# A change to a kernel

A Trainium2 kernel in Tile. Each change is traced through the code before it is run; then its result is given, and at the end why.

## The inputs

From the reference program:

~~~python
D_MODEL = 1024
BATCH = 1
SEQ = 1024
DEPTH = 1
HEAD_DIM = 64
D_ATTN = D_MODEL // 2
D_RWKV = D_MODEL - D_ATTN
D_MIX = D_ATTN + D_RWKV
N_ATTN_HEADS = D_ATTN // HEAD_DIM
N_RWKV_HEADS = D_RWKV // HEAD_DIM
DILATED_BRANCHES = ((128, 1), (512, 4), (2048, 16))
Q_BLOCK = 128
LORA_DECAY = 32
LORA_AAA = 32
LORA_MV = 32
LORA_GATE = 96
D_FF = 4 * D_MODEL
NORM_EPS = 1e-6
GN_EPS = 64e-5
N_SHIFT = 3 * D_RWKV + LORA_DECAY + LORA_AAA + LORA_GATE
N_COLS_FIRST = 3 * D_ATTN + N_SHIFT
N_COLS_REST = N_COLS_FIRST + LORA_MV
kernel_name = "hybrid_dilated_attn_rwkv7_sandwich"
_drawn_inputs = setup_inputs
def setup_inputs(seed: int = 0) -> dict:
    key = jax.random.key(seed)
    ks = iter(jax.random.split(key, 40))
    f32 = jnp.float32
    nrm = lambda shape, scale: jax.random.normal(next(ks), shape, f32) * scale
    gain = lambda shape: 1.0 + nrm(shape, 0.05)
    L1 = DEPTH - 1
    return {
        "x": nrm((BATCH, SEQ, D_MODEL), 1.0),
        "norm_mix_pre": gain((DEPTH, D_MODEL)),
        "norm_mix_post": gain((DEPTH, D_MODEL)),
        "norm_ffn_pre": gain((DEPTH, D_MODEL)),
        "norm_ffn_post": gain((DEPTH, D_MODEL)),
        "w_in_first": nrm((D_MODEL, N_COLS_FIRST), D_MODEL ** -0.5),
        "w_in_rest": nrm((L1, D_MODEL, N_COLS_REST), D_MODEL ** -0.5),
        "mu_shift": jax.random.uniform(next(ks), (DEPTH, N_SHIFT), f32),
        "mu_shift_mv": jax.random.uniform(next(ks), (L1, LORA_MV), f32),
        "attn_out_gain": gain((DEPTH, D_ATTN)),
        "decay_w0": jax.random.uniform(next(ks), (DEPTH, D_RWKV), f32, -5.0, 0.0),
        "decay_up": nrm((DEPTH, LORA_DECAY, D_RWKV), 0.5 * LORA_DECAY ** -0.5),
        "aaa_a0": nrm((DEPTH, D_RWKV), 0.1),
        "aaa_up": nrm((DEPTH, LORA_AAA, D_RWKV), 0.5 * LORA_AAA ** -0.5),
        "mv_v0": nrm((L1, D_RWKV), 0.5),
        "mv_up": nrm((L1, LORA_MV, D_RWKV), 0.5 * LORA_MV ** -0.5),
        "gate_up": nrm((DEPTH, LORA_GATE, D_RWKV), LORA_GATE ** -0.5),
        "k_k": 0.85 + nrm((DEPTH, D_RWKV), 0.1),
        "k_a": 1.0 + nrm((DEPTH, D_RWKV), 0.1),
        "r_k": nrm((DEPTH, N_RWKV_HEADS, HEAD_DIM), 0.1),
        "gn_w": gain((DEPTH, D_RWKV)),
        "gn_b": nrm((DEPTH, D_RWKV), 0.02),
        "w_out": nrm((DEPTH, D_MIX, D_MODEL), D_MIX ** -0.5),
        "w_ffn_up": nrm((DEPTH, D_MODEL, D_FF), D_MODEL ** -0.5),
        "w_ffn_down": nrm((DEPTH, D_FF, D_MODEL), D_FF ** -0.5),
    }
def setup_inputs(seed=0):
    import zlib
    import numpy as np
    out = dict(_drawn_inputs(seed))
    spreads = {}
    factors = {'decay_up': 5.252, 'aaa_a0': 3.836, 'gn_w': 3.302, 'gn_b': 8.0}
    for name, (base, spread) in spreads.items():
        noise = np.random.default_rng([zlib.crc32(name.encode()), seed]).standard_normal(out[name].shape)
        drawn = base * np.exp(spread * noise) if base else spread * noise
        out[name] = __import__('jax').numpy.asarray(drawn.astype(out[name].dtype))
    for name, factor in factors.items():
        out[name] = (out[name] * factor).astype(out[name].dtype)
    return out
~~~

## The kernel

This version passes the check below. Parts that the changes do not touch are left out, as marked.

~~~python
# ... lines 1 to 4 stand in the diff
from concourse import mybir
F32 = mybir.dt.float32
F32R = mybir.dt.float32r
I32 = mybir.dt.int32
AF = mybir.ActivationFunctionType
OP = mybir.AluOpType
AX = mybir.AxisListType
PSUM = bass.MemoryType.PSUM
DRAM = bass.MemoryType.DRAM
P = 128
S = 1024
D = 1024
KB = D // P
NH = 8
DH = 64
CH = 64
DFF = 4 * D
NORM_EPS = 1e-6
GN_EPS = 64e-5
MAGIC = 0x5F3759DF
DECAY = 0.5 * math.exp(-0.5)
NEG = 1e30
XG = (0, 1, 0, 1, 1, 0, 1, 0)
# ... lines 28 to 34 stand in the diff
    dbg = dbg or {}
    def mm(o, lhsT, rhs, start=True, stop=True):
        return PE.matmul(o, lhsT, rhs, start=start, stop=stop, skip_group_check=True)
    def mm3(o, lh, ll, rh, rl, start, stop):
        mm(o, lh, rh, start, False)
        mm(o, ll, rh, False, False)
        mm(o, lh, rl, False, stop)
    with (
        tc.tile_pool(name="const", bufs=1) as cp,
        tc.tile_pool(name="stage", bufs=2) as stg,
        tc.tile_pool(name="small", bufs=2) as sm,
        tc.tile_pool(name="psum", bufs=2, space=PSUM) as ps,
        tc.tile_pool(name="dram", bufs=1, space=DRAM) as dp,
    ):
        c = cp.tile([P, CC_N], F32, name="cst")
# ... lines 50 to 56 stand in the diff
            m = sm.tile([P, 64], F32, name=f"rsm_{nm}", tag="rsm" + tg)[:p, :n]
            V.tensor_scalar(ti, xin.bitcast(I32), 1, None, op0=OP.logical_shift_right)
            V.tensor_scalar(y.bitcast(I32), ti, -1, MAGIC, op0=OP.mult, op1=OP.add)
            for _ in range(3):
                V.tensor_tensor(m, y, y, OP.mult)
                V.scalar_tensor_tensor(m, m, -0.5, xin, OP.mult, OP.mult)
                V.scalar_tensor_tensor(y, m, 1.5, y, OP.add, OP.mult)
# ... lines 64 to 67 left out
        def rstd1(y, ssum, nm):
            sq_, v_, m = (sm.tile([P, 1], F32, name=f"r1{c_}_{nm}", tag="r1" + c_, bufs=4) for c_ in "svm")
            A.activation(sq_, ssum, AF.Sqrt, scale=1.0 / D, bias=eps)
            V.tensor_scalar(v_, ssum, -0.5 / D, -0.5 * NORM_EPS, op0=OP.mult, op1=OP.add)
            V.reciprocal(y, sq_)
            V.tensor_tensor(m, y, y, OP.mult)
            V.tensor_tensor(m, m, v_, OP.mult)
            V.scalar_tensor_tensor(y, m, 1.5, y, OP.add, OP.mult)
        r_d = dp.tile([S, 512], F32, name="r_d")
        a_d = dp.tile([S, 512], F32, name="a_d")
        g_d = dp.tile([S, 512], F32, name="g_d")
# ... lines 79 to 84 stand in the diff
        hpool = left.__enter__()
        hT = hpool.tile([P, 2, KB, S], F32R, name="hT", tag="big")
        ev_ctx = tc.tile_pool(name="ev", bufs=2)
        evp = ev_ctx.__enter__()
        def gcopy(dst, src):
            G.tensor_scalar(dst, src, 1.0, 0.0, op0=OP.mult, op1=OP.add)
        def load_w(src, nm):
            raw = stg.tile([P, KB, P], F32, name=f"wr_{nm}", tag="wr")
            nc.sync.dma_start(raw, src)
            hi = stg.tile([P, KB, P], F32R, name=f"wh_{nm}", tag="wh")
            lo = stg.tile([P, KB, P], F32R, name=f"wl_{nm}", tag="wl")
            A.activation(hi, raw, AF.Copy)
            return raw, hi, lo
        wslab = lambda i: win[i].rearrange("p (k m) -> p k m", k=KB)
        def proj_mm(nm, hf, hi, lo):
            pz = ps.tile([P, 512], F32, name=f"z_{nm}_{hf}", tag="z")
            ts = slice(hf * 512, hf * 512 + 512)
            for k in range(KB):
                mm3(pz, hi[:, k, :], lo[:, k, :], hT[:, 0, k, ts], hT[:, 1, k, ts], k == 0, k == KB - 1)
            return pz
        def proj(nm, blk, evac):
            raw, hi, lo = load_w(wslab(blk), nm)
# ... lines 107 to 114 left out
        with tc.tile_pool(name="xin", bufs=1, side="right") as xp:
# ... lines 116 to 118 left out
            one = l0.tile([1, P], F32, name="one")
# ... lines 120 to 124 left out
            def norm_x(t):
                xt, tt = xs[t], slice(t * P, (t + 1) * P)
                sq = xp.tile([P, D], mybir.dt.bfloat16, name=f"xsq{t}", tag="sq")
# ... lines 128 to 136 left out
                for q in range(2):
                    tag = ("w", "w") if t % 2 == 0 else ("a", "b")
                    pt = ps.tile([P, 4, P], F32, name=f"xT{t}_{q}", tag=tag[q], bufs=2 if tag[q] == "w" else 1)
# ... lines 140 to 238 left out
        ka2 = cp.tile([P, 8], F32, name="ka2")
        V.tensor_scalar(ka2[:, 0:4], pr[:, PC_KA:PC_KA + 4], 0.5, None, op0=OP.mult)
        V.tensor_scalar(ka2[:, 4:8], pr[:, PC_KA:PC_KA + 4], -0.5, 1.0, op0=OP.mult, op1=OP.add)
        mk32 = cp.tile([P, 64], I32, name="mk32")
        V.tensor_copy(mk32, c[:, CC_MK32:CC_MK32 + 64])
        with tc.tile_pool(name="lora", bufs=1, side="right") as lp:
# ... lines 245 to 260 left out
            V.scalar_tensor_tensor(sg[0:32], z2[:, 0:S], pr[0:32, PC_MUL + 1:PC_MUL + 2], sg[0:32], OP.mult, OP.add)
            A.activation(sg[0:32], sg[0:32], AF.Tanh, scale=0.5)
            A.activation(sg[64:128], zl[64:128], AF.Tanh, scale=0.5)
            V.tensor_scalar(sg[0:32], sg[0:32], 0.5, 0.5, op0=OP.mult, op1=OP.add)
            V.tensor_scalar(sg[64:128], sg[64:128], 0.5, 0.5, op0=OP.mult, op1=OP.add)
            sgh = lp.tile([P, S], F32R, name="sgh")
            sgl = lp.tile([P, S], F32R, name="sgl")
            A.activation(sgh, sg, AF.Copy)
            V.tensor_tensor(sgl, sg, sgh.bitcast(F32), OP.subtract)
            for t in range(8):
                pg = ps.tile([P, 512], F32, name=f"g{t}", tag="w")
                tt = slice(t * P, (t + 1) * P)
                mm3(pg, sgh[:, tt], sgl[:, tt], gh, gl, True, True)
                go = lp.tile([P, 512], F32, name=f"go{t}", tag="go", bufs=2)
                A.activation(go, pg, AF.Copy)
                nc.scalar.dma_start(g_d[t * P:(t + 1) * P, :], go)
        l0_ctx.__exit__(None, None, None)
        rk_ctx = tc.tile_pool(name="rwkv", bufs=1, side="right")
        rp = rk_ctx.__enter__()
        def d_full(d, h):
            v = d[h * 8:h * 8 + 8]
            return bass.AP(tensor=v.tensor, offset=v.offset, ap=[[64, 64], [4160, 8], [1, 64]])
# ... lines 283 to 400 stand in the diff
                V.tensor_tensor(t, Gt[:, i, i + 1:].unsqueeze(1).to_broadcast([64, nj, nk]),
# ... lines 402 to 516 stand in the diff
                zt_ = evp.tile([P, 512], F32, name=f"ev_{nm}_{hf}", tag="ev", bufs=3)
                if shift:
                    zb = evp.tile([P, 513], F32, name=f"eb_{nm}_{hf}", tag="eb")
                    if hf == 0:
                        G.memset(zb[:, 0:1], 0.0)
                    else:
                        gcopy(zb[:, 0:1], last[0][:, 512:513])
                    last[0] = zb
                    A.activation(zb[:, 1:513], pz, AF.Copy, scale=pr[:, PC_MU + i:PC_MU + i + 1])
                    A.activation(zt_, pz, AF.Copy, scale=mu1[:, i:i + 1])
# ... lines 527 to 552 stand in the diff
        evp = ev_ctx.__enter__()
        w2_ctx = tc.tile_pool(name="w2", bufs=4, side="right")
        w2p = w2_ctx.__enter__()
        at_ctx = tc.tile_pool(name="attn", bufs=2, side="right")
        ap_ = at_ctx.__enter__()
        stripT = ap_.tile([P, S], F32, name="stripT", bufs=1)
        nc.sync.dma_start(stripT, strip)
        def attn_pair(p):
            QS, KH, KL = [], [], []
            for h in range(2):
                qr = ap_.tile([P, S], F32, name=f"qr{p}_{h}", tag="raw")
                for d in range(2):
                    nc.sync.dma_start(qr[own[d]], zs_d[12 + p, h * 64:h * 64 + 64, :])
                qs = ap_.tile([P, S], F32R, name=f"qs{p}_{h}", tag="qs")
                G.tensor_scalar(qs, qr, -0.125, 0.0, op0=OP.mult, op1=OP.add)
                V.scalar_tensor_tensor(qs[64:128], qr[64:128], -0.125, qs[64:128].bitcast(F32), OP.mult, OP.subtract)
                QS.append(qs)
            for h in range(2):
                kr = ap_.tile([P, S], F32, name=f"kr{p}_{h}", tag="raw")
                for d in range(2):
                    nc.sync.dma_start(kr[own[d]], zs_d[16 + p, h * 64:h * 64 + 64, :])
# ... lines 574 to 582 left out
            for q in range(2):
                pt = ps.tile([P, 4, P], F32, name=f"vt{p}_{q}", tag="y", bufs=1)
# ... lines 585 to 590 left out
            def av(po, i, ii, PTs):
# ... lines 592 to 594 left out
            for qg in range(2):
                po = ps.tile([P, 4, P], F32, name=f"po{p}_{qg}", tag="b", bufs=1)
                for ii in range(4):
# ... lines 598 to 600 left out
                    for h in range(2):
# ... lines 602 to 604 left out
                        for k in range(nbk):
                            lo, hi = 512 * k, min(w, 512 * k + 512)
# ... lines 607 to 616 left out
                        for k in range(nbk):
                            nb_ = min(4, i + 1 - 4 * k)
                            pt = ps.tile([P, 4, P], F32, name=f"pT{p}_{i}_{h}_{k}", tag="ac"[k], bufs=1)
# ... lines 620 to 632 left out
                pt = ps.tile([P, 4, P], F32, name=f"pot{p}_{qg}", tag="y", bufs=1)
                for ii in range(4):
                    PE.transpose(pt[:, ii], oT[:, ii], ident)
                V.reciprocal(rden[:, 4 * qg:4 * qg + 4], den[:, 4 * qg:4 * qg + 4])
                ao = ap_.tile([P, 4, 2, 64], F32, name=f"ao{p}_{qg}", tag="oT", bufs=1)
                V.tensor_tensor(ao.rearrange("p t h c -> p (t h) c"), pt.rearrange("p t (h c) -> p (t h) c", h=2),
                                rden[:, 4 * qg:4 * qg + 4].rearrange("p t h -> p (t h)").unsqueeze(2).to_broadcast([P, 8, 64]), OP.mult)
# ... lines 640 to 642 left out
        def load_wo(k, pool, tag):
# ... lines 644 to 646 left out
            if k < 4:
                ga = pr[:, PC_GATT + k:PC_GATT + k + 1]
                A.activation(w[:, 0], raw, AF.Copy, scale=ga)
                V.scalar_tensor_tensor(w[:, 1], raw, ga, w[:, 0].bitcast(F32), OP.mult, OP.subtract)
            else:
                A.activation(w[:, 0], raw, AF.Copy)
                G.tensor_tensor(w[:, 1], raw, w[:, 0].bitcast(F32), OP.subtract)
        for p in range(3):
# ... lines 655 to 661 stand in the diff
                load_wo(3 + 2 * p, w2p, "w2")
        ev_ctx.__exit__(None, None, None)
        left.__exit__(None, None, None)
        if "R" in dbg:
            nc.sync.dma_start(dbg["R"], r_d)
        mix_ctx = tc.tile_pool(name="mix", bufs=2)
# ... lines 668 to 671 left out
        nc.sync.dma_start(gpM, grow[1:2, :].to_broadcast([P, D]))
        gF = mp.tile([P, D], F32, name="gF", bufs=1)
        nc.sync.dma_start(gF, grow[2:3, :].to_broadcast([P, D]))
        BF = mybir.dt.bfloat16
        sa = cp.tile([P, 2, 8], F32, name="sa")
        def half_t(t, m, g, tag):
            pt = ps.tile([P, 4, P], F32, name=f"mxt{g}{t}", tag=tag, bufs=2 if tag in "zw" else 1)
            for j in range(4):
                PE.transpose(pt[:, j], m[:, j * P:(j + 1) * P], ident)
            mx = stg.tile([P, 2, 4, P], F32R, name=f"mx{g}{t}", tag="wh" if g == "r" else "wl")
            A.activation(mx[:, 0], pt, AF.Copy)
# ... lines 683 to 688 left out
        def half_a(t, tag):
# ... lines 690 to 692 left out
            s_ = sa[:, 0, t:t + 1]
# ... lines 694 to 704 left out
        def mix_x1(t, pm, y=None):
            tt = slice(t * P, (t + 1) * P)
            xt = mp.tile([P, D], F32, name=f"xr{t}", tag="xr", bufs=1)
            nc.sync.dma_start(xt, x[tt, :])
            st = sm.tile([P, 8], F32, name=f"st{t}", tag="st", bufs=4)
            jm = mp.tile([P, 512], BF, name=f"jm{t}", tag="jm", bufs=1)
            if y is None:
                y = mp.tile([P, D], F32, name=f"y{t}", tag="y")
                src = pm
            else:
                src = [y[:, n * 512:n * 512 + 512] for n in range(2)]
# ... lines 716 to 734 left out
        def mix_h2(t, yg):
            tt = slice(t * P, (t + 1) * P)
            for q in range(2):
                pt = ps.tile([P, 4, P], F32, name=f"h2t{t}_{q}", tag="cy"[q], bufs=1)
# ... lines 739 to 744 left out
        with tc.high_priority(offset=PRI[3]):
# ... lines 746 to 800 left out
        with tc.tile_pool(name="ffn", bufs=1) as fp:
# ... lines 802 to 804 left out
            for fb in range(NFB):
                FB = BL[fb]
                us, ws = [], []
                for j in range(FB):
                    cb = sum(BL[:fb]) + j
                    hi, lo = early[cb] if cb in early else up_w(cb)
                    u = fp.tile([P, 2, S], F32R, name=f"u{cb}", tag="u", bufs=4)
                    for hf in range(2):
                        ts = slice(hf * 512, hf * 512 + 512)
# ... lines 814 to 827 left out
                for t in range(8):
                    tt = slice(t * P, (t + 1) * P)
                    for n in range(2):
# ... lines 831 to 838 left out
                        if fb == NFB - 1:
                            if n == 0:
                                xt = stg.tile([P, D], F32, name=f"xf{t}", tag="wr")
                                nc.sync.dma_start(xt, x_d[tt, :])
                                st = sm.tile([P, 8], F32, name=f"sf{t}", tag="st", bufs=4)
# ... lines 844 to 855 left out
def host_layout(inp):
    f = lambda n: np.asarray(inp[n])
    t = {}
    t["x"] = f("x")[0]
    par = np.zeros((P, PC_N), np.float32)
    cb = lambda v: v.reshape(-1, P).T
# ... lines 862 to 869 left out
    par[:, PC_A0:PC_A0 + 4] = cb(f("aaa_a0")[0])
    par[:, PC_KK:PC_KK + 4] = cb(f("k_k")[0])
    par[:, PC_KA:PC_KA + 4] = cb(f("k_a")[0])
    par[:, PC_RK:PC_RK + 4] = cb(f("r_k")[0].reshape(-1))
    t["par"] = par
    cst = np.zeros((P, CC_N), np.float32)
# ... lines 876 to 883 stand in the diff
    cst[:, CC_MK32:CC_MK32 + 64] = np.tile(m32, (2, 1))
    d = np.arange(P)[:, None] + 896 - np.arange(1024)[None, :]
    cnt = ((d >= 0) & (d <= 128)) * 1.0 + ((d >= 0) & (d <= 512) & (d % 4 == 0)) + ((d >= 0) & (d % 16 == 0))
    t["strip"] = np.where(cnt > 0, -np.log(np.maximum(cnt, 1)), NEG).astype(np.float32)
    t["cst"] = cst
    w = f("w_in_first")
    tile_w = lambda m: m.reshape(KB, P, -1, P).transpose(2, 1, 0, 3).reshape(-1, P, KB * P)
    blocks = [tile_w(w[:, 3072:3200]), tile_w(np.tile(w[:, 3200:3232], (1, 4))), tile_w(w[:, 1536:3072]), tile_w(w[:, :1536])]
    t["win"] = np.ascontiguousarray(np.concatenate(blocks, 0))
    t["wup_lora"] = np.ascontiguousarray(np.stack([f("decay_up")[0], f("aaa_up")[0]], 1))
    t["gup"] = f("gate_up")[0]
    t["gnwb"] = np.concatenate([f("gn_w"), f("gn_b")], 0)
    t["grow"] = np.concatenate([f("norm_mix_pre"), f("norm_mix_post"), f("norm_ffn_pre"), f("norm_ffn_post")], 0)
    t["wout"] = f("w_out")[0]
    t["wup"] = np.ascontiguousarray(tile_w(f("w_ffn_up")[0]))
    t["wdown"] = f("w_ffn_down")[0]
    return t
_INS = ["x", "par", "cst", "strip", "win", "wup_lora", "gup", "gnwb", "grow", "wout", "wup", "wdown"]
def kernel(**inputs):
    import concourse.bacc as _bacc
    from concourse.bass_utils import run_bass_kernel_spmd as _run
# ... lines 905 to 907 left out
    for name in _INS:
        a = np.ascontiguousarray(t[name])
        arrays[f"in_{name}_dram"] = a
        args.append(nc.dram_tensor(f"in_{name}_dram", a.shape, mybir.dt.from_np(a.dtype), kind="ExternalInput").ap())
    args.append(nc.dram_tensor("out_0_dram", (S, D), F32, kind="ExternalOutput").ap())
# ... lines 913 to 916 left out
~~~

## The check

Each version is built for the chip and then run in the instruction-level simulator with its race detector on. The run must end, and the outputs must be finite and agree with the reference within bounds. A version can fail by a data race, a semaphore race, a deadlock, NaN or inf, wrong values, a read of memory that it has not written, or a refusal by the build. The simulator fills memory that was never written with NaN and refuses most reads of bytes that still belong to an earlier tile. Tile gives a tile its slot at its first write; tiles of one tag take their slots in the order in which the code first writes them, while other ready work may be reordered; a deadlock over slots is found when the kernel is built.

## Change 1, to the kernel above

~~~diff
--- before.py
+++ after.py
@@ -1,4 +1,5 @@
 import math
+from contextlib import nullcontext
 import numpy as np
 import concourse.bass as bass
 import concourse.tile as tile
@@ -28,7 +29,7 @@
 PRI = (300, 600, 3500, 2500)
 PC_GPRE, PC_GFFN, PC_GATT, PC_MU, PC_MUL = 0, 8, 16, 20, 32
 PC_W0, PC_A0, PC_KK, PC_KA, PC_RK, PC_N = 34, 38, 42, 46, 50, 54
-CC_ID, CC_BONE, CC_MASK, CC_MK32, CC_N = 0, 128, 130, 322, 386
+CC_ID, CC_BONE, CC_MASK, CC_MK32, CC_N = 0, 128, 130, 258, 322
 def hybrid_kernel(tc, x, par, cst, strip, win, wup_lora, gup, gnwb, grow, wout, wup, wdown, out, dbg=None):
     nc = tc.nc
     PE, V, A, G = nc.tensor, nc.vector, nc.scalar, nc.gpsimd
@@ -50,7 +51,7 @@
         pr = cp.tile([P, PC_N], F32, name="par")
         ident = c[:, CC_ID:CC_ID + 128]
         bone = c[:, CC_BONE:CC_BONE + 2]
-        mask = c[:, CC_MASK:CC_MASK + 192].rearrange("p (a t) -> p a t", a=3)
+        mask = c[:, CC_MASK:CC_MASK + 128].rearrange("p (a t) -> p a t", a=2)
         def rsqrt(y, xin, n, nm, tg=""):
             p = xin.shape[0]
             ti = sm.tile([P, 64], I32, name=f"rsi_{nm}", tag="rsi" + tg)[:p, :n]
@@ -79,6 +80,10 @@
         x_d = dp.tile([S, D], F32, name="x_d")
         t_d = dp.tile([2, 512, S], F32, name="t_d")
         zs_d = dp.tile([24, P, S], F32, name="zs_d")
+        ar_d = dp.tile([8, P, 2, 4, P], F32, name="ar_d")
+        bk_d = dp.tile([8, P, 2, 4, P], F32, name="bk_d")
+        v_d = dp.tile([S, 512], F32, name="v_d")
+        vc_d = dp.tile([S, 512], F32, name="vc_d")
         n_d = [dp.tile([16, 4160], F32, name=f"n_d{i}") for i in range(3)]
         z_d = [dp.tile([16, 4160], F32, name=f"z_d{i}") for i in range(3)]
         left = tc.tile_pool(name="hT", bufs=1)
@@ -283,118 +288,127 @@
         def d_blk(d):
             v = d[0:16]
             return bass.AP(tensor=v.tensor, offset=v.offset, ap=[[1040, 64], [64, 16], [1, 16]])
-        NC8 = 8
-        NBUF = 2
         own = (slice(0, 64), slice(64, 128))
-        def names(B, qt):
-            nm = f"{B}_{qt}"
-            def t5(name, tag=None, bufs=1):
-                return rp.tile([P, 512], F32, name=f"{name}_{nm}", tag=tag or name, bufs=bufs)
-            def t8(name, tag=None, bufs=1):
-                return rp.tile([P, NC8, 64], F32, name=f"{name}_{nm}", tag=tag or name, bufs=bufs)
-            def bank(name, tag, shape=(P, NC8, 64), bufs=1):
-                return ps.tile(list(shape), F32, name=f"{name}_{nm}", tag=tag, bufs=bufs)
-            return nm, slice(qt * 256, qt * 256 + 256), slice(2 * B * P, 2 * (B + 1) * P), t5, t8, bank
-        c3 = lambda ap: ap.rearrange("p (c t) -> p c t", c=NC8)
+        lo, hi = own
         fl = lambda ap: ap.rearrange("p a t -> p (a t)")
-        two = lambda ap: ap.rearrange("p (a t) -> p a t", a=2)
-        rows = lambda d: d.rearrange("(a p) t -> p a t", p=P)
-        slabs = lambda i, ts: zs_d[i:i + 2, :, ts].rearrange("a p t -> p a t")
-        halves = [slice(0, 256), slice(256, 512)]
-        def stage_a(B, qt):
-            nm, ts, bs, t5, t8, bank = names(B, qt)
-            col = lambda base, a: pr[:, base + 2 * B + a:base + 2 * B + a + 1]
-            cum, k_, tha, r_ = t5("cum"), t5("kz"), t5("tha"), t5("rz")
-            nc.sync.dma_start(two(cum), rows(t_d[0, bs, ts]))
-            nc.sync.dma_start(two(k_), slabs(4 + 2 * B, ts))
-            nc.sync.dma_start(two(tha), rows(t_d[1, bs, ts]))
-            nc.sync.dma_start(two(r_), slabs(2 * B, ts))
-            Pt = rp.tile([P, NC8, 65], F32, name=f"P_{nm}", tag="P")
-            G.memset(Pt[:, :, 0:1], 1.0)
-            A.activation(Pt[:, :, 1:65], c3(cum), AF.Exp, scale=-DECAY)
-            A.activation(cum, cum, AF.Exp, scale=DECAY)
-            Pi = cum
-            Pc = sm.tile([P, NC8], F32, name=f"Pc_{nm}", tag="Pc", bufs=4)
-            G.tensor_scalar(Pc, Pt[:, :, 64], 1.0, 0.0, op0=OP.mult, op1=OP.add)
-            sq = t5("sq")
-            for a, hv in enumerate(halves):
-                A.activation(sq[:, hv], k_[:, hv], AF.Square, scale=col(PC_KK, a))
-            pst = bank("pst", "a", (P, 512))
-            for t in range(4):
-                mm(pst[:, 2 * t:2 * t + 2], sq[:, t * P:(t + 1) * P], bone)
-            n1 = sm.tile([P, 8], F32, name=f"n1_{nm}", tag="n1")
-            n2 = sm.tile([P, 8], F32, name=f"n2_{nm}", tag="n2")
-            V.tensor_scalar(n1, pst[:, 0:8], 1e-24, None, op0=OP.max)
-            rsqrt(n2, n1, 8, f"kk{nm}", "k")
-            nb = t5("nb", "sq")
-            V.tensor_copy(nb.rearrange("p (a c) -> p a c", c=64), n2.unsqueeze(2).to_broadcast([P, 8, 64]))
-            pn = bank("pn", "a", (P, 512))
-            for t in range(4):
-                PE.transpose(pn[:, t * P:(t + 1) * P], nb[:, t * P:(t + 1) * P], ident)
-            kk = t5("kk")
-            for a, hv in enumerate(halves):
-                V.scalar_tensor_tensor(kk[:, hv], k_[:, hv], col(PC_KK, a), pn[:, hv], OP.mult, OP.mult)
-            AM = rp.tile([P, NC8, 3, 64], F32, name=f"AM_{nm}", tag="AM", bufs=3)
-            K3 = rp.tile([P, NC8, 3, 64], F32, name=f"K3_{nm}", tag="K3")
-            G.tensor_tensor(AM[:, :, 1, :], c3(r_), Pt[:, :, 1:65], OP.mult)
-            V.tensor_tensor(AM[0:64, :, 0, :], c3(kk)[0:64], Pt[0:64, :, 0:64], OP.mult)
-            G.tensor_tensor(AM[64:128, :, 2, :], c3(kk)[64:128], Pt[64:128, :, 0:64], OP.mult)
-            b2 = t5("b2", "sq")
-            V.scalar_tensor_tensor(b2, tha, 1.0, kk, OP.add, OP.mult)
-            V.tensor_tensor(K3[0:64, :, 0, :], c3(b2)[0:64], c3(Pi)[0:64], OP.mult)
-            V.tensor_tensor(K3[64:128, :, 2, :], c3(b2)[64:128], c3(Pi)[64:128], OP.mult)
-            km = tha
-            for a, hv in enumerate(halves):
-                b = 2 * B + a
-                V.tensor_scalar(km[:, hv], tha[:, hv], ka2[:, b:b + 1], ka2[:, 4 + b:5 + b], op0=OP.mult, op1=OP.add)
-            V.tensor_tensor(km, km, k_, OP.mult)
-            V.tensor_tensor(K3[:, :, 1, :], c3(km), c3(Pi), OP.mult)
-            RBK = rp.tile([P, 2, NC8, 64], F32, name=f"RBK_{nm}", tag="RBK", bufs=3)
-            N = t8("N", bufs=2)
-            mb = lambda i, sl: mask[sl, i:i + 1, :].to_broadcast([sl.stop - sl.start, 4, 64])
-            lo, hi, al = own[0], own[1], slice(0, 128)
-            for g in range(2):
-                cs = slice(4 * g, 4 * g + 4)
-                p0, p1 = (ps.tile([P, 4, P], F32, name=f"p{h}_{nm}_{g}", tag="w") for h in range(2))
-                for i in range(4):
-                    cc = 4 * g + i
-                    mm(p0[:, i], fl(K3[lo, cc, 0:2]), fl(AM[lo, cc, 0:2]))
-                    mm(p1[:, i], fl(K3[hi, cc, 1:3]), fl(AM[hi, cc, 1:3]))
-                V.tensor_tensor(N[lo, cs], p0[lo, :, 0:64], mb(2, lo), OP.mult)
-                V.tensor_tensor(N[hi, cs], p1[hi, :, 64:128], mb(2, hi), OP.mult)
-                V.tensor_tensor(AM[hi, cs, 0, :], p0[hi, :, 0:64], mb(1, hi), OP.mult)
-                V.tensor_tensor(AM[lo, cs, 2, :], p1[lo, :, 64:128], mb(1, lo), OP.mult)
-                V.tensor_tensor(RBK[:, 0, cs], p0[:, :, 64:128], mb(0, al), OP.mult)
-                V.tensor_tensor(RBK[:, 1, cs], p1[:, :, 0:64], mb(0, al), OP.mult)
-            nd = n_d[(4 * B + qt) % 3]
+        c8 = lambda ap: ap.rearrange("p (c t) -> p c t", t=64)
+        bc = lambda ap, n: ap.unsqueeze(2).to_broadcast([ap.shape[0], ap.shape[1], n])
+        PcL = rp.tile([64, 16, 4, 2], F32, name="PcL")
+        BON = rp.tile([P, 8, 4, 2], F32, name="BON")
+        gwb = rp.tile([P, 2, 512], F32, name="gwb")
+        for q in range(2):
+            nc.sync.dma_start(gwb[:, q], gnwb[q:q + 1, :].to_broadcast([P, 512]))
+        TRs = [rp.tile([P, 2, 4, 2, 2, 64], F32, name=f"TR{i}") for i in range(2)]
+        Zps = [rp.tile([P, 17, 64], F32, name=f"Zp{i}") for i in range(2)]
+        Rts = [rp.tile([P, 8, 64], F32, name=f"Rt{i}") for i in range(2)]
+        for i in range(2):
+            G.memset(TRs[i][hi].rearrange("p c q h s t -> p (c q h) s t")[:, :, 1, :], 0.0)
+            G.memset(Zps[i], 0.0)
+            G.memset(Rts[i], 0.0)
+        def t5(name, tag, bufs=1):
+            return rp.tile([P, 512], F32, name=name, tag=tag, bufs=bufs)
+        def bank(name, tag, shape=(P, 8, 64), bufs=1):
+            return ps.tile(list(shape), F32, name=name, tag=tag, bufs=bufs)
+        def pre_pair(p):
+            col = lambda base: pr[:, base + p:base + p + 1]
+            bs, hv = slice(p * P, (p + 1) * P), (slice(0, 512), slice(512, 1024))
+            ks = []
+            pst = bank(f"pst{p}", "a", (P, 512))
+            for f in range(2):
+                k_ = t5(f"kz{p}_{f}", "Y", 2)
+                nc.sync.dma_start(k_, zs_d[4 + p, :, hv[f]])
+                ks.append(k_)
+                sq = t5(f"sq{p}_{f}", "bv")
+                A.activation(sq, k_, AF.Square, scale=col(PC_KK))
+                for t in range(4):
+                    mm(pst[:, 8 * f + 2 * t:8 * f + 2 * t + 2], sq[:, t * P:(t + 1) * P], bone)
+            n1 = sm.tile([P, 16], F32, name=f"n1_{p}", tag="n1")
+            n2 = sm.tile([P, 16], F32, name=f"n2_{p}", tag="n2")
+            V.tensor_scalar(n1, pst[:, 0:16], 1e-24, None, op0=OP.max)
+            rsqrt(n2, n1, 16, f"kk{p}", "k")
+            for f in range(2):
+                k_ = ks[f]
+                cum, tha, r_ = t5(f"cum{p}_{f}", "W"), t5(f"tha{p}_{f}", "Z"), t5(f"rz{p}_{f}", "N", 2)
+                nc.sync.dma_start(cum, t_d[0, bs, hv[f]])
+                nc.sync.dma_start(tha, t_d[1, bs, hv[f]])
+                nc.sync.dma_start(r_, zs_d[p, :, hv[f]])
+                Pt = rp.tile([P, 8, 65], F32, name=f"P{p}_{f}", tag="P")
+                G.memset(Pt[:, :, 0:1], 1.0)
+                A.activation(Pt[:, :, 1:65], c8(cum), AF.Exp, scale=-DECAY)
+                A.activation(cum, cum, AF.Exp, scale=DECAY)
+                for h in range(2):
+                    gcopy(PcL[:, 8 * f:8 * f + 8, p, h], Pt[own[h], :, 64])
+                nb = t5(f"nb{p}_{f}", "bv")
+                V.tensor_copy(c8(nb), bc(n2[:, 8 * f:8 * f + 8], 64))
+                pn = bank(f"pn{p}_{f}", "b", (P, 512))
+                for t in range(4):
+                    PE.transpose(pn[:, t * P:(t + 1) * P], nb[:, t * P:(t + 1) * P], ident)
+                kk = t5(f"kk{p}_{f}", "gg")
+                V.scalar_tensor_tensor(kk, k_, col(PC_KK), pn, OP.mult, OP.mult)
+                km = t5(f"km{p}_{f}", "X")
+                A.activation(km, tha, AF.Identity, scale=ka2[:, p:p + 1], bias=ka2[:, 4 + p:5 + p])
+                V.tensor_tensor(km, km, k_, OP.mult)
+                ar = rp.tile([P, 8, 2, 64], F32, name=f"ar{p}_{f}", tag="HV", bufs=2)
+                bk = rp.tile([P, 8, 2, 64], F32, name=f"bk{p}_{f}", tag=("AR", "K3")[f])
+                G.tensor_tensor(ar[:, :, 1, :], c8(r_), Pt[:, :, 1:65], OP.mult)
+                V.tensor_tensor(ar[:, :, 0, :], c8(kk), Pt[:, :, 0:64], OP.mult)
+                V.scalar_tensor_tensor(tha, tha, 1.0, kk, OP.add, OP.mult)
+                V.tensor_tensor(bk[:, :, 0, :], c8(tha), c8(cum), OP.mult)
+                V.tensor_tensor(bk[:, :, 1, :], c8(km), c8(cum), OP.mult)
+                for d, src in ((ar_d, ar), (bk_d, bk)):
+                    for c_ in range(2):
+                        nc.sync.dma_start(d[4 * f:4 * f + 4, :, c_, p, :].rearrange("t n m -> n t m"),
+                                          src[:, c_::2].rearrange("p t s m -> p t (s m)"))
+                V.scalar_tensor_tensor(r_, r_, col(PC_RK), km, OP.mult, OP.mult)
+                pb = bank(f"pb{p}_{f}", "a", (P, 512))
+                for t in range(4):
+                    mm(pb[:, 2 * t:2 * t + 2], r_[:, t * P:(t + 1) * P], bone)
+                V.tensor_copy(BON[:, 4 * f:4 * f + 4, p, :], pb[:, 0:8].rearrange("p (t h) -> p t h", h=2))
+        def stage_a(n, after):
+            ar = rp.tile([P, 2, 4, 2, 64], F32, name=f"AR{n}", tag="AR")
+            k3 = rp.tile([P, 2, 4, 2, 64], F32, name=f"K3{n}", tag="K3")
+            fm = lambda t: t.rearrange("p c q s m -> p (c q s m)")
+            nc.sync.dma_start(fm(ar), ar_d[n].rearrange("n c q m -> n (c q m)"))
+            nc.sync.dma_start(fm(k3), bk_d[n].rearrange("n c q m -> n (c q m)"))
+            T1 = rp.tile([P, 2, 4, 2, 2, 64], F32, name=f"T1_{n}", tag="T1", bufs=2)
+            T2 = TRs[n % 2]
+            N = rp.tile([P, 8, 64], F32, name=f"N{n}", tag="N", bufs=2)
+            for c_ in range(2):
+                pp = [bank(f"p{h}_{n}_{c_}", "w", (P, 4, 2, 64), 2) for h in range(2)]
+                with tc.issue_after(after) if after is not None else nullcontext():
+                  for q in range(4):
+                    for h in range(2):
+                        mm(pp[h][:, q], k3[own[h], c_, q].rearrange("p s m -> p (s m)"), ar[own[h], c_, q].rearrange("p s m -> p (s m)"))
+                for h in range(2):
+                    V.tensor_tensor(T1[:, c_, :, h], pp[h], mask.unsqueeze(1).to_broadcast([P, 4, 2, 64]), OP.mult)
+            nd = n_d[n % 3]
             for h in range(2):
-                nc.sync.dma_start(d_full(nd, h), N[own[h]])
-            for a, hv in enumerate(halves):
-                V.scalar_tensor_tensor(r_[:, hv], r_[:, hv], col(PC_RK, a), km[:, hv], OP.mult, OP.mult)
-            bon = sm.tile([P, 8], F32, name=f"bon_{nm}", tag="bon", bufs=4)
-            pb = bank("pb", "a", (P, 512))
-            for t in range(4):
-                mm(pb[:, 2 * t:2 * t + 2], r_[:, t * P:(t + 1) * P], bone)
-            V.tensor_copy(bon, pb[:, 0:8])
-            TK = rp.tile([P, 2, NC8, 64], F32, name=f"TK_{nm}", tag="TK", bufs=3)
+                src = T1[lo, :, :, h, 0, :].rearrange("p c q m -> p (c q) m")
+                nc.sync.dma_start(d_full(nd, h), src)
+                nc.sync.dma_start(N[own[h]], src)
+            flat = lambda t: t.rearrange("p c q h s m -> p (c q h) s m")
+            A.activation(flat(T2[lo])[:, :, 1, :], flat(T1[lo])[:, :, 1, :], AF.Copy)
             for h in range(2):
-                pt = bank(f"ptk{h}", "a")
-                for cc in range(NC8):
-                    PE.transpose(pt[:, cc], fl(K3[own[h], cc, h:h + 2]), ident[own[h], own[h]])
-                A.activation(TK[:, h], pt, AF.Copy)
-            return dict(AM=AM, RBK=RBK, N=N, TK=TK, bon=bon, Pc=Pc)
-        def stage_b(B, qt, st):
-            nm, ts, bs, t5, t8, bank = names(B, qt)
+                nc.sync.dma_start(T1[lo, :, :, h].rearrange("p c q s m -> p (c q) (s m)"),
+                                  ar_d[n, own[h]].rearrange("n c q m -> n (c q) m"))
+            pt = [bank(f"ptk{h}_{n}", "ab"[h]) for h in range(2)]
+            for cq in range(8):
+                for h in range(2):
+                    PE.transpose(pt[h][:, cq], k3[own[h], cq // 4, cq % 4].rearrange("p s m -> p (s m)"), ident[own[h], own[h]])
+            for h in range(2):
+                A.activation(T2[:, :, :, h, 0, :].rearrange("p c q m -> p (c q) m"), pt[h], AF.Copy)
+            return dict(T1=T1, T2=T2, N=N)
+        def stage_b(n, st):
             N = st["N"]
-            nd, zd = n_d[(4 * B + qt) % 3], z_d[(4 * B + qt) % 3]
-            Gt = rp.tile([64, 16, 16], F32, name=f"G_{nm}", tag="G", bufs=2)
+            nd, zd = n_d[n % 3], z_d[n % 3]
+            Gt = rp.tile([64, 16, 16], F32, name=f"G{n}", tag="G", bufs=2)
             nc.sync.dma_start(Gt, d_blk(nd))
-            Zt = rp.tile([64, 16, 16], F32, name=f"Zt_{nm}", tag="Zt")
+            Zt = rp.tile([64, 16, 16], F32, name=f"Zt{n}", tag="Zt")
             G.memset(Zt, 0.0)
             Zf, Gf = fl(Zt), fl(Gt)
             G.memset(Zf[:, 0:256:17], 1.0)
             V.tensor_copy(Zf[:, 1:255:17], Gf[:, 1:255:17])
-            tmp = rp.tile([64, 256], F32, name=f"tmp_{nm}", tag="tmp")
+            tmp = rp.tile([64, 256], F32, name=f"tmp{n}", tag="tmp")
             for i in range(13, -1, -1):
                 nj, nk = 14 - i, 15 - i
                 t = tmp[:, :nj * nk].rearrange("p (j k) -> p j k", j=nj)
@@ -402,115 +416,105 @@
                                 Zt[:, i + 1:, i + 2:].rearrange("p k j -> p j k"), OP.mult)
                 V.tensor_reduce(Zt[:, i, i + 2:], t, axis=AX.X, op=OP.add)
             nc.sync.dma_start(d_blk(zd), Zt)
-            Z = t8("Z", bufs=2)
+            Z = rp.tile([P, 8, 64], F32, name=f"Z{n}", tag="Z")
             for h in range(2):
                 nc.sync.dma_start(Z[own[h]], d_full(zd, h))
-            X, W = t8("X"), t8("W")
+            X = rp.tile([P, 8, 64], F32, name=f"X{n}", tag="X")
+            W = rp.tile([P, 8, 64], F32, name=f"W{n}", tag="W")
             V.transpose(fl(X), fl(Z))
-            pu = bank("qu1", "b")
-            for cc in range(NC8):
+            pu = bank(f"qu1_{n}", "b")
+            for cc in range(8):
                 for h in (0, 64):
                     mm(pu[h:h + 64, cc], N[h:h + 64, cc], X[h:h + 64, cc])
             A.activation(W, pu, AF.Copy)
-            pu = bank("qu2", "b")
-            for cc in range(NC8):
+            pu = bank(f"qu2_{n}", "b")
+            for cc in range(8):
                 for h in (0, 64):
                     mm(pu[h:h + 64, cc], W[h:h + 64, cc], Z[h:h + 64, cc])
-            V.copy_predicated(Z, mk32.unsqueeze(1).to_broadcast([P, NC8, 64]), pu)
+            V.copy_predicated(Z, mk32.unsqueeze(1).to_broadcast([P, 8, 64]), pu)
             V.transpose(fl(X), fl(Z))
-            pu = bank("qu3", "b", (P, NC8, 32))
-            for cc in range(NC8):
+            pu = bank(f"qu3_{n}", "b", (P, 8, 32))
+            for cc in range(8):
                 for h in (0, 64):
                     mm(pu[h + 32:h + 64, cc], N[h:h + 32, cc, 32:64], X[h:h + 32, cc, 0:32])
             for h in (0, 64):
                 A.activation(W[h + 32:h + 64, :, 0:32], pu[h + 32:h + 64], AF.Copy)
-            pu = bank("qu4", "b", (P, NC8, 32))
-            for cc in range(NC8):
+            pu = bank(f"qu4_{n}", "b", (P, 8, 32))
+            for cc in range(8):
                 for h in (0, 64):
                     mm(pu[h:h + 32, cc], W[h + 32:h + 64, cc, 0:32], Z[h + 32:h + 64, cc, 32:64])
-            for h in (0, 64):
-                A.activation(Z[h:h + 32, :, 32:64], pu[h:h + 32], AF.Copy)
-            st["Z"] = Z
-        def stage_c(B, qt, st, prev):
-            nm, ts, bs, t5, t8, bank = names(B, qt)
-            AM, RBK, TK, Z, bon, Pc = (st[k] for k in ("AM", "RBK", "TK", "Z", "bon", "Pc"))
-            v_ = t5("vz")
-            nc.sync.dma_start(two(v_), slabs(8 + 2 * B, ts))
-            HV = rp.tile([P, 2, NC8, 64], F32, name=f"HV_{nm}", tag="HV")
-            VU = rp.tile([P, 2, NC8, 64], F32, name=f"VU_{nm}", tag="VU")
-            pv = bank("pv", "y", (P, 4, 2, 64))
+            Zp = Zps[n % 2]
+            zv = Zp[:, 0:16].rearrange("p (c h) m -> p c h m", h=2)
+            for h in range(2):
+                A.activation(zv[lo, :, h, :], Z[own[h]], AF.Copy, scale=-0.5)
+            for h in range(2):
+                A.activation(zv[0:32, :, h, 32:64], pu[64 * h:64 * h + 32], AF.Copy, scale=-0.5)
+            st["Zp"] = Zp
+        def stage_c(n, st, HV, nHV):
+            T1, T2, Zp = st["T1"], st["T2"], st["Zp"]
+            VU = rp.tile([P, 2, 8, 64], F32, name=f"VU{n}", tag="VU")
+            Y = t5(f"Y{n}", "Y", 2)
+            for c_ in range(2):
+                tt = slice(n * P + 64 * c_, n * P + 64 * c_ + 64)
+                nc.sync.dma_start(fl(VU[hi, c_]), vc_d[tt, :])
+            for c_ in range(2):
+                O = bank(f"O{n}_{c_}", "c")
+                for i in range(8):
+                    mm(O[:, i], T1[:, c_, i // 2, i % 2].rearrange("p s m -> p (s m)"), HV[:, c_, i], i == 0, False)
+                Rt = Rts[c_]
+                A.activation(Rt[lo], O[lo], AF.Copy)
+                HX = rp.tile([64, 8, 64], F32, name=f"HX{n}_{c_}", tag="HX")
+                G.tensor_tensor(HX, HV[lo, c_], Rt[lo], OP.subtract)
+                U = bank(f"U{n}_{c_}", "y")
+                for i in range(8):
+                    mm(U[:, i], fl(Zp[:, 8 * c_ + i:8 * c_ + i + 2]), Rt[:, i])
+                A.activation(VU[lo, c_], U[lo], AF.Copy)
+                for i in range(8):
+                    ends[n] = mm(O[:, i], T2[:, c_, i // 2, i % 2].rearrange("p s m -> p (s m)"), VU[:, c_, i], False, True).ins
+                A.activation(c8(Y)[own[c_]], O[hi], AF.Copy)
+                if n == 7 and c_ == 1:
+                    break
+                dst = HV[lo, 1] if c_ == 0 else nHV[lo, 0]
+                V.tensor_tensor(HX, O[lo], HX, OP.add)
+                V.tensor_tensor(dst, HX, bc(PcL[:, 2 * n + c_].rearrange("p q h -> p (q h)"), 64), OP.mult)
+            ts = slice(n * P, (n + 1) * P)
+            ysq = t5(f"ysq{n}", "ysq")
+            A.activation(ysq, Y, AF.Square)
+            vr = sm.tile([P, 8], F32, name=f"vr{n}", tag="vr")
+            rs = sm.tile([P, 8], F32, name=f"rs{n}", tag="rs")
+            V.tensor_reduce(vr, c8(ysq), axis=AX.X, op=OP.add)
+            V.tensor_scalar(vr, vr, 1.0 / DH, GN_EPS, op0=OP.mult, op1=OP.add)
+            rsqrt(rs, vr, 8, f"gn{n}", "g")
+            bv, gg = t5(f"bv{n}", "bv"), t5(f"gg{n}", "gg")
+            nc.sync.dma_start(bv, v_d[ts, :])
+            nc.sync.dma_start(gg, g_d[ts, :])
+            V.tensor_tensor(c8(bv), c8(bv), bc(BON[:, n].rearrange("p q h -> p (q h)"), 64), OP.mult)
+            G.tensor_tensor(bv, bv, gwb[:, 1], OP.add)
+            V.tensor_tensor(c8(Y), c8(Y), bc(rs, 64), OP.mult)
+            G.tensor_tensor(Y, Y, gwb[:, 0], OP.mult)
+            V.tensor_tensor(Y, Y, bv, OP.add)
+            G.tensor_tensor(Y, Y, gg, OP.mult)
+            nc.sync.dma_start(r_d[ts, :], Y)
+        def new_HV(n):
+            HV = rp.tile([P, 2, 8, 64], F32, name=f"HV{n}", tag="HV", bufs=2)
+            for c_ in range(2):
+                tt = slice(n * P + 64 * c_, n * P + 64 * c_ + 64)
+                nc.sync.dma_start(fl(HV[hi, c_]), vc_d[tt, :])
+            return HV
+        def v_out(p, hf, zt_):
+            pv = bank(f"pv{p}_{hf}", "y")
             for t in range(4):
-                PE.transpose(fl(pv[:, t]), v_[:, t * P:(t + 1) * P], ident)
-            mv = sm.tile([P, 4, 2], F32, name=f"mv_{nm}", tag="mv")
-            V.tensor_reduce(fl(mv), pv.rearrange("p t h c -> p (t h) c"), axis=AX.X, op=OP.add)
-            V.tensor_scalar(fl(mv), fl(mv), 1.0 / DH, None, op0=OP.mult)
-            bv = rp.tile([P, 2, 2 * P], F32, name=f"bv_{nm}", tag="bv")
-            for a in range(2):
-                V.tensor_tensor(bv[:, :, a * P:(a + 1) * P].rearrange("p t (h c) -> p t h c", h=2), pv[:, 2 * a:2 * a + 2],
-                                bon[:, 4 * a:4 * a + 4].rearrange("p (t h) -> p t h", h=2).unsqueeze(3).to_broadcast([P, 2, 2, 64]), OP.mult)
-            for q in range(2):
-                for h in range(2):
-                    V.tensor_tensor(HV[own[1 - h], h, q::2, :], pv[own[q], :, h, :],
-                                    mv[own[q], :, h:h + 1].to_broadcast([64, 4, 64]), OP.subtract)
-            A.activation(VU[64:128, 0], HV[64:128, 0], AF.Copy)
-            A.activation(VU[0:64, 1], HV[0:64, 1], AF.Copy)
-            for h in range(2):
-                if prev is None:
-                    G.memset(HV[own[h], h, 0:8:4, :], 0.0)
-                else:
-                    A.activation(HV[own[h], h, 0:8:4, :], prev[own[h]], AF.Copy)
-            nxt = rp.tile([P, 2, 64], F32, name=f"Hn_{nm}", tag="Hn", bufs=2) if qt < 3 else None
-            for ci in range(4):
-                pc = ps.tile([P, 3, 2, 64], F32, name=f"pc_{nm}_{ci}", tag="c", bufs=1)
-                cs = [(a, h, 4 * a + ci) for a in range(2) for h in range(2)]
-                for a, h, cc in cs:
-                    mm(pc[own[h], 0, a], AM[:, cc, 2 * h, :], HV[:, h, cc, :])
-                Rt = sm.tile([P, 2, 64], F32, name=f"R_{nm}_{ci}", tag="R")
-                A.activation(Rt, pc[:, 0], AF.Copy)
-                for a, h, cc in cs:
-                    lastmm = mm(pc[own[h], 1, a], Z[own[h], cc], Rt[own[h], a])
-                V.tensor_scalar(VU[own[0], 0, ci:8:4, :], pc[own[0], 1], -0.5, None, op0=OP.mult)
-                A.activation(VU[own[1], 1, ci:8:4, :], pc[own[1], 1], AF.Copy, scale=-0.5)
-                if ci == 3 and qt == 3:
-                    break
-                for a, h, cc in cs:
-                    mm(pc[own[h], 2, a], TK[:, h, cc, :], VU[:, h, cc, :])
-                HP = sm.tile([P, 2, 64], F32, name=f"HP_{nm}_{ci}", tag="HP")
-                for a, h, cc in cs:
-                    hs = own[h]
-                    A.activation(HP[hs, a], HV[hs, h, cc, :], AF.Copy, scale=Pc[hs, cc:cc + 1])
-                    dst = nxt[hs, a] if ci == 3 else HV[hs, h, cc + 1, :]
-                    V.scalar_tensor_tensor(dst, pc[hs, 2, a], Pc[hs, cc:cc + 1], HP[hs, a], OP.mult, OP.add)
-            py = [ps.tile([P, 4, 64], F32, name=f"py{h}_{nm}", tag="w") for h in range(2)]
-            with tc.issue_after(lastmm.ins):
-                for cc in range(NC8):
-                    o = own[cc % 2]
-                    for h in range(2):
-                        mm(py[h][o, cc // 2], RBK[:, h, cc, :], VU[:, h, cc, :], True, False)
-                        mm(py[h][o, cc // 2], AM[own[h], cc, 1, :], HV[own[h], h, cc, :], False, True)
-            ysq = rp.tile([P, 2, 4, 64], F32, name=f"ysq_{nm}", tag="ysq")
-            for h in range(2):
-                A.activation(ysq[:, h], py[h], AF.Square)
-            vr = sm.tile([P, 8], F32, name=f"vr_{nm}", tag="vr")
-            rs = sm.tile([P, 8], F32, name=f"rs_{nm}", tag="rs")
-            V.tensor_reduce(vr, ysq.rearrange("p h t c -> p (h t) c"), axis=AX.X, op=OP.add)
-            V.tensor_scalar(vr, vr, 1.0 / DH, GN_EPS, op0=OP.mult, op1=OP.add)
-            rsqrt(rs, vr, 8, f"gn{nm}", "g")
-            yo = rp.tile([P, 2, 2 * P], F32, name=f"yo_{nm}", tag="yo")
-            for h in range(2):
-                V.tensor_tensor(yo.rearrange("p t (a c) -> p a t c", a=2)[:, :, :, own[h]], py[h].rearrange("p (a t) c -> p a t c", a=2),
-                                rs[:, 4 * h:4 * h + 4].rearrange("p (a t) -> p a t", a=2).unsqueeze(3).to_broadcast([P, 2, 2, 64]), OP.mult)
-            gg = rp.tile([P, 2, 2 * P], F32, name=f"gg_{nm}", tag="gg")
-            nc.sync.dma_start(gg, g_d[ts, bs].rearrange("(t p) c -> p t c", p=P))
-            gn = rp.tile([P, 2, 2 * P], F32, name=f"gn_{nm}", tag="gn")
-            for q in range(2):
-                nc.sync.dma_start(gn[:, q], gnwb[q:q + 1, bs].to_broadcast([P, 2 * P]))
-            G.tensor_tensor(yo, yo, gn[:, 0].unsqueeze(1).to_broadcast([P, 2, 2 * P]), OP.mult)
-            G.tensor_tensor(bv, bv, gn[:, 1].unsqueeze(1).to_broadcast([P, 2, 2 * P]), OP.add)
-            V.tensor_tensor(yo, yo, bv, OP.add)
-            G.tensor_tensor(yo, yo, gg, OP.mult)
-            nc.sync.dma_start(r_d[ts, bs].rearrange("(t p) c -> p t c", p=P), yo)
-            return nxt
+                PE.transpose(fl(pv[:, 2 * t:2 * t + 2]), zt_[:, t * P:(t + 1) * P], ident)
+            mv = sm.tile([P, 8], F32, name=f"mv{p}_{hf}", tag="mv")
+            V.tensor_reduce(mv, pv, axis=AX.X, op=OP.add)
+            V.tensor_scalar(mv, mv, 1.0 / DH, None, op0=OP.mult)
+            vt = evp.tile([P, 512], F32, name=f"vt{p}_{hf}", tag="ev", bufs=3)
+            vc = evp.tile([P, 512], F32, name=f"vc{p}_{hf}", tag="ev", bufs=3)
+            A.activation(c8(vt), pv, AF.Copy)
+            V.tensor_tensor(c8(vc), pv, bc(mv, 64), OP.subtract)
+            for d, src in ((v_d, vt), (vc_d, vc)):
+                nc.sync.dma_start(d[hf * 512:hf * 512 + 512, p * P:(p + 1) * P].rearrange("(t q) m -> q t m", q=P),
+                                  src.rearrange("p (t m) -> p t m", t=4))
         def proj_spill(nm, i, shift):
             last = [None]
             def ev(hf, pz):
@@ -527,26 +531,41 @@
                     G.tensor_tensor(zt_, zt_, zb[:, 0:512], OP.add)
                 else:
                     A.activation(zt_, pz, AF.Copy)
-                nc.sync.dma_start(zs_d[i, :, hf * 512:hf * 512 + 512], zt_)
+                if 8 <= i < 12:
+                    v_out(i - 8, hf, zt_)
+                else:
+                    nc.sync.dma_start(zs_d[i, :, hf * 512:hf * 512 + 512], zt_)
             proj(nm, 2 + i, ev)
-        inproj = [(f"{n}{b}", 4 * j + b, True) for B in range(2) for j, n in ((1, "k"), (0, "r"), (2, "v")) for b in (2 * B, 2 * B + 1)]
-        inproj += [(f"{n}{p}", 12 + 4 * j + p, False) for p in range(4) for j, n in ((0, "aq"), (1, "ak"), (2, "av"))]
-        units = [(B, qt) for B in range(2) for qt in range(4)]
-        state, H = {}, None
-        for u in inproj[:4]:
-            proj_spill(*u)
+        for p in range(4):
+            proj_spill(f"k{p}", 4 + p, True)
+            proj_spill(f"r{p}", p, True)
+            if p > 0:
+                with tc.high_priority(offset=PRI[0]):
+                    pre_pair(p - 1)
+        filler = [(f"v{p}", 8 + p, True) for p in range(4)]
+        filler += [(f"{n}{p}", 12 + 4 * j + p, False) for p in range(4) for j, n in ((0, "aq"), (1, "ak"), (2, "av"))]
+        with tc.high_priority(offset=PRI[0]):
+            pre_pair(3)
+        state, HV, done, ends = {}, None, 0, {}
         for n in range(10):
+            if 0 <= n - 2 < 8:
+                with tc.high_priority(offset=PRI[2]):
+                    if HV is None:
+                        HV = new_HV(0)
+                        G.memset(HV[lo, 0], 0.0)
+                    nHV = new_HV(n - 1) if n - 1 < 8 else None
+                    stage_c(n - 2, state.pop(n - 2), HV, nHV)
+                    HV = nHV
             if n < 8:
                 with tc.high_priority(offset=PRI[0]):
-                    state[n] = stage_a(*units[n])
+                    state[n] = stage_a(n, ends.get(n - 2))
             if 0 <= n - 1 < 8:
                 with tc.high_priority(offset=PRI[1]):
-                    stage_b(*units[n - 1], state[n - 1])
-            if 0 <= n - 2 < 8:
-                with tc.high_priority(offset=PRI[2]):
-                    H = stage_c(*units[n - 2], state.pop(n - 2), H)
-            for u in inproj[3 * n + 4:min(3 * n + 7, 18)]:
+                    stage_b(n - 1, state[n - 1])
+            for u in filler[done:done + (4 if n == 0 else 1)]:
                 proj_spill(*u)
+            done += 4 if n == 0 else 1
+        left_over = filler[done:]
         rk_ctx.__exit__(None, None, None)
         ev_ctx.__exit__(None, None, None)
         ev_ctx = tc.tile_pool(name="ev2", bufs=2)
@@ -655,7 +674,7 @@
             with tc.high_priority(offset=PRI[3]):
                 attn_pair(p)
             if p == 0:
-                for u in inproj[18:]:
+                for u in left_over:
                     proj_spill(*u)
             else:
                 load_wo(2 + 2 * p, w2p, "w2")
@@ -876,8 +895,8 @@
     cst[:, CC_ID:CC_ID + 128] = np.eye(P)
     cst[:, CC_BONE:CC_BONE + 2] = np.kron(np.eye(2), np.ones((64, 1)))
     s_, t_ = np.meshgrid(np.arange(64), np.arange(64), indexing="ij")
-    m3 = np.stack([(s_ <= t_) * 1.0, (s_ < t_) * 1.0, (s_ < t_) * -0.5], 1)
-    cst[:, CC_MASK:CC_MASK + 192] = np.tile(m3, (2, 1, 1)).reshape(P, 192)
+    m2 = [np.stack([(s_ < t_) * f, (s_ <= t_) * 1.0], 1) for f in (-0.5, 1.0)]
+    cst[:, CC_MASK:CC_MASK + 128] = np.concatenate(m2, 0).reshape(P, 128)
     m32 = np.zeros((64, 64))
     m32[0:16, 16:32] = 1
     m32[32:48, 48:64] = 1
~~~

### Trace

1. The hunks in order.
- Import of `nullcontext`.
- `CC_MK32` 322→258, `CC_N` 386→322, and `mask` shrinks to [P,2,64].
- New DRAM tiles `ar_d`, `bk_d`, `v_d`, `vc_d`.
- RWKV body rewritten: `pre_pair`, `stage_a/b/c`, `new_HV`, `v_out`. It adds persistent tiles `PcL`, `BON`, `gwb`, `TRs`, `Zps`, `Rts`, shares rwkv tags (Y, bv, W, Z, N, gg, X, HV, AR, K3) and uses PSUM tags a, b, c, y, w.
- `proj_spill` sends blocks 8..11 to `v_out`.
- New schedule: k and r projections with `pre_pair`, then `stage_c`, `stage_a`, `stage_b`, fillers for each n.
- `left_over` replaces `inproj[18:]`.
- Host mask `m2`.

2. Constants and counts. 130+128=258 and 258+64=322. `m2` concatenates to [128,2,64]: rows 0-63 hold (-0.5 strict, inclusive), rows 64-127 hold (strict, inclusive). `filler` has 16 entries; `done` ends at 4+9=13, so `left_over` is ak3-side work only: index 13..15 = aq3, ak3, av3. Pairs 0..2 are projected before `attn_pair(0)`.

3. Writers before readers in DRAM.
- `pre_pair(p)` reads `zs_d[4+p]` and `zs_d[p]`, both spilled in trip p or earlier in code.
- `ar_d[4f:4f+4, :, c_, p]` over p 0..3, f 0..1, c_ 0..1 covers the whole tile before `stage_a(0)`. The source `src[:, c_::2]` is 4 chunks × 128, matching.
- `v_d` and `vc_d` are written by the four fillers at n=0; the first reader is `new_HV(0)` at n=2.
- The printed lines show no remaining reader of `zs_d[8..11]`.

4. PSUM space. z 2, w 2, a, b, c, y one each: 8 banks. Every new shape is 512 fp32 per partition, except qu3/qu4 at 256. `bank(..., "w", ..., 2)` agrees with the pool's `bufs=2`.

5. Slot cycles?
- Tag Y, 2 slots: `kz p_0` and `kz p_1` are both live until `km`, so 2 slots suffice.
- Tag bv, 1 slot: sq0, sq1, nb0, nb1. Each is released by PE work that does not need the next tile.
- Tag a: `pst` is released by `n1`, then come `pb0` and `pb1`.
- Tag ev, 3 slots, for `zt_`, `vt` and `vc`. The next `zt_` waits only on their DMAs.
- HV, 2 slots: `HV(n-1)` needs the slot of `HV(n-3)`, which `stage_c(n-3)` released.
- T1, 2 slots: `T1_n` needs `stage_c(n-2)`, which now precedes it in code.
- `issue_after(ends[n-2])` points backward. `stage_c(n-2)` needs nothing from `stage_a(n)`.

No cycle forms.

6. Written before read in SBUF.
- T2: lo s=1 comes from the T1 copy, s=0 on all partitions from `pt[h]`, hi s=1 from the memset zeros. Nothing overwrites those zeros.
- `Zp`: memset in full. Index 8c_+i+1 reaches 16, inside the 17 rows.
- `Rts` hi is zero.
- `HV[lo,0]` comes from the memset or the previous `dst`; `HV[lo,1]` is written at c_=0.
- `VU[hi]` comes by DMA, `VU[lo,c_]` from U.
- `W[h+32:h+64,:,0:32]` and `pu[64h:64h+32]` are written by the lines just before their reads.
- The DMA into `T1[lo,...]` overwrites N and RB only after `src` and the T2 copy read them; Tile tracks those reads on one tile.

7. Accumulation in O. This is the new PSUM idiom. `mm(O[:, i], ..., i == 0, False)` sets start once. The Trainium skill, PSUM — Partial Sum Buffer, states that `first_mm` clears the bits of the whole bank on the quadrants written, and that a later matmul without it overwrites where the bit is clear. M=128 covers all four quadrants, and i=1..7 use disjoint columns, so each overwrites and sets its bits. U sits in tag y, a different bank, so its `start=True` matmuls leave O's bits alone. The second pass therefore adds. The same page says that hardware allows a synchronised read in mid-group, such as `A.activation(Rt[lo], O[lo])`.

8. Row tiles into one bank? The same page warns that different row tiles may not write one bank together. In `stage_a`, h=0 (rows 0-63) writes `pp[0]` and h=1 writes `pp[1]`, two live w tiles. The transposes go to `pt[0]` in a and `pt[1]` in b. O and U matmuls use all 128 rows. In qu1..qu4 the two row tiles write different quadrants of the bank.

9. Values, chunk algebra.
- `pp[h]`: partitions (b|k, time), free (kk|r, time). After the mask: lo s0 = N, lo s1 = RB, hi s0 = AK strict, hi s1 = RK.
- After the DMA, T1 lo = [kkP | rP] by channel. Pass 1 gives O lo = R, O hi = rᵀH + RKᵀV.
- `Zp` = -0.5·Z, with the upper-right block taken as -0.5·qu4, so U lo is the old VU. The old code applied the -0.5 after the matmul.
- Pass 2 adds B U + K V to O lo, and RBᵀU + 0 to O hi.
- `HX = H - R`, then `O[lo] + HX` = H + update, times Pc: the old recurrence.
- H−R+R adds only fp32 rounding.
- The old h=1 layout put k before b; the uniform layout now matches the single mask.

10. Index orders. In T1, T2, `PcL[:, 2n+c_]` and `BON[:, n]`, i = 2·pair+h. `vc_d` columns are p·128+h·64, the same order. N, Z and `pu` use cc = 4c+q, with the head on partitions. `zv[lo, cc, h]` sits at row 2cc+h = 8c+2q+h, matching `Zp[8c_+i]`. `PcL` chunk 8f+j is global chunk 2n+c_. `n2` columns 8f+2t+h match the `nb` blocks that are transposed to head partitions. `BON` tile 4f+t is time tile n, with time on partitions as in Y.

11. Operand legality.
- `G.tensor_tensor(HX, HV[lo], Rt[lo])` is SBUF only, both inputs starting at 0.
- `V.tensor_tensor(HX, O[lo], HX)` has one PSUM input.
- `AF.Identity` takes pointer scale and bias.
- `mask...to_broadcast([P,4,2,64])` has three free dims. `T1[:, c_, :, h]` also has three.
- Partition-shifted writes: `A.activation(c8(Y)[own[0]], O[hi])` goes 64→0, as does the `zv` copy for h=1. Both have one input and start on 32-aligned partitions.
- `gcopy(PcL[...], Pt[own[1], :, 64])` is a GpSimd move from partitions 64-127 to 0-63. The Trainium skill, GPSIMD Engine Reference, says each core works on its own 16 partitions in ordinary compute. It does not say that a shifted operand is refused. This stays open.

12. SBUF space. The rwkv pool in KiB per partition: TR 16, Zp 8.5, Rt 4, gwb 4, T1 16, HV 8, AR 4, K3 4, VU 4, Y 4, N 4, seven 2 KiB tags (bv, W, Z, gg, X, ysq, HX) 14, P about 2, G/Zt/tmp 4, PcL and BON under 1. That is about 97. The removed tags came to about 96: AM 18, RBK 12, TK 12, K3 6, and about 48 in smaller tags. Growth is near 1 KiB, and the pools beside it are partly left out, so the total cannot be formed.

13. Weighing. No fault is certain on the printed lines. Two possibilities remain, both at build time: refusal of the partition-shifted `gcopy`, and SBUF space. The riskiest new access is the two-pass accumulation into O, closed by `i == 0` on a full-partition matmul with U in tag y. The version is expected to pass.

Verdict before the run: it passes the check (chance of passing: 62 in 100).

### Result

The version passed the check. It also gave the right result on a Trainium2 chip.

## Why change 1 passed

A near version failed with a data race:

~~~text
PsumBankConflict: PSUM bank conflict (core 0): PE WRITE(ptk0_0_1771) and the earlier PE WRITE(ptk0_0_1771) both use PSUM bank 4, partitions 0-31, and nothing orders them: the earlier instruction is PE instruction #858 and engine PE is only synchronized with PE instructions through #826. PSUM collision: two Tensor Engine matmuls from different row tiles (stationary operands at SBUF partitions 0 and 64, tiling mode 64x128) write the same PSUM bank quadrant (partitions 0-127 and 0-127) without ordering. The PE array runs different row tiles of one tiling mode concurrently; on trn2 this is NRT error 1004 (PSUM_COLLISION) at 4 or more fp32 columns per matmul and silently wrong sums at 1-2 columns [cut]
~~~

From that version to this one:

~~~diff
--- before.py
+++ after.py
@@ -392,10 +392,10 @@
                 nc.sync.dma_start(T1[lo, :, :, h].rearrange("p c q s m -> p (c q) (s m)"),
                                   ar_d[n, own[h]].rearrange("n c q m -> n (c q) m"))
-            for c_ in range(2):
-                pt = bank(f"ptk{n}_{c_}", "a", (P, 4, 2, 64))
-                for q in range(4):
-                    for h in range(2):
-                        PE.transpose(pt[:, q, h], k3[own[h], c_, q].rearrange("p s m -> p (s m)"), ident[own[h], own[h]])
-                A.activation(T2[:, c_, :, :, 0, :].rearrange("p q h m -> p (q h) m"), pt.rearrange("p q h m -> p (q h) m"), AF.Copy)
+            pt = [bank(f"ptk{h}_{n}", "ab"[h]) for h in range(2)]
+            for cq in range(8):
+                for h in range(2):
+                    PE.transpose(pt[h][:, cq], k3[own[h], cq // 4, cq % 4].rearrange("p s m -> p (s m)"), ident[own[h], own[h]])
+            for h in range(2):
+                A.activation(T2[:, :, :, h, 0, :].rearrange("p c q m -> p (c q) m"), pt[h], AF.Copy)
             return dict(T1=T1, T2=T2, N=N)
         def stage_b(n, st):
~~~

The change interleaves PE work from two row tiles in `stage_a`: `k3[own[0]]` starts at partition 0, `k3[own[1]]` at partition 64, and each transpose writes all 128 PSUM partitions. The rule is in the Trainium skill, PSUM — Partial Sum Buffer: different row tiles may not write one bank at the same time, and software must keep them apart. The message states the same rule.

The near version had `pt = bank(f"ptk{n}_{c_}", "a", (P, 4, 2, 64))`, and `PE.transpose(pt[:, q, h], ...)` alternated h=0 and h=1 into that one tile. The message names it: both writes are to `ptk0_0_1771`, PSUM bank 4, stationary operands at SBUF partitions 0 and 64, nothing ordering them. Disjoint columns did not help.

This version has `pt = [bank(f"ptk{h}_{n}", "ab"[h]) for h in range(2)]`. Head 0's eight transposes of 64 columns fill the 512 columns of tag a, head 1's fill tag b, so each bank is written by one row tile. The kernel before the change used tag a for both heads, but as two successive tiles `ptk{h}` in one slot, the second waiting for the ScalarE copy of the first. The matmuls into `pp[h]` are protected the same way, by two live tiles of tag w.

The trace in hindsight. Step 8 decided it: `pt[0]` in a, `pt[1]` in b. Step 13 ranked O as riskiest; the near version's fault lay at step 8's lines.

Step 2 is false in "`left_over` is ak3-side work only": it holds aq3, ak3 and av3, as the step then lists. Step 12 is false in "about 48 in smaller tags" and "Growth is near 1 KiB": those tags sum to about 51 KiB, the old pool to about 99 rather than 96, so the pool shrinks by about 2. Step 5 is inexact in "The next `zt_` waits only on their DMAs": for a v block no DMA reads `zt_`, and its slot is released by the transposes into `pv`; that still forms no cycle.

The result settles the partition-shifted `gcopy` (built, right on the chip) and SBUF space. Step 3's last point, step 4's bank count and step 12 rested partly on left-out lines.

To carry over. When a change interleaves PE matmuls or transposes whose operands start at different SBUF partitions, such as 0 and 64, check that no two row tiles of one tiling mode write the same PSUM bank and quadrant unordered; disjoint columns of one tile do not separate them.
